# A change to a kernel

A Trainium2 kernel in Tile. Each change is traced through the code before it is run; then its result is given, and at the end why.

## The inputs

From the reference program:

~~~python
D_MODEL = 1024
BATCH = 1
SEQ = 256
DEPTH = 1
ATT_HEADS = 8
ATT_HEAD_DIM = 128
ATT_WIDTH = ATT_HEADS * ATT_HEAD_DIM
MOBA_BLOCK = 256
MOBA_TOPK = 3
Q_CHUNK = 128
ROPE_THETA = 500000.0
ROPE_DIM = ATT_HEAD_DIM // 4
GDN_HEADS = 8
GDN_KDIM = 128
GDN_VDIM = 128
GDN_KWIDTH = GDN_HEADS * GDN_KDIM
GDN_VWIDTH = GDN_HEADS * GDN_VDIM
CONV_WIDTH = 4
GDN_CHUNK = 64
EPS = 1e-6
NEG = -1e30
IN_SPLITS = [ATT_WIDTH, ATT_WIDTH, ATT_WIDTH, ATT_WIDTH,
             GDN_KWIDTH, GDN_KWIDTH, GDN_VWIDTH, GDN_VWIDTH,
             GDN_HEADS, GDN_HEADS,
             D_MODEL, D_MODEL]
IN_COLS = int(sum(IN_SPLITS))
IN_OFFSETS = [int(o) for o in np.cumsum(IN_SPLITS)[:-1]]
PLE_DIM = 256
MLA_HEADS = 8
MLA_NOPE_DIM = 64
MLA_ROPE_DIM = 32
MLA_V_DIM = 64
Q_LORA_RANK = 384
KV_LORA_RANK = 256
SB_HEADS = 8
SB_HEAD_DIM = 64
MLA_WIDTH = MLA_HEADS * MLA_V_DIM
SB_WIDTH = SB_HEADS * SB_HEAD_DIM
MIX_WIDTH = MLA_WIDTH + SB_WIDTH
ROPE_THETA_2 = 10000.0
Q_BLOCK = 128
def setup_inputs(seed=0):
    out = dict(first_inputs(seed))
    for name, value in second_inputs(seed + 1).items():
        if name != "x":
            out[name + "_2"] = value
    return out
def setup_inputs(seed=0):
    import zlib
    import numpy as np
    out = dict(_drawn_inputs(seed))
    spreads = {}
    factors = {'b_router_2': 2.797, 'b_gu_2': 8.0, 'b_dn_2': 8.0, 'g_ple_2': 22.497}
    for name, (base, spread) in spreads.items():
        noise = np.random.default_rng([zlib.crc32(name.encode()), seed]).standard_normal(out[name].shape)
        drawn = base * np.exp(spread * noise) if base else spread * noise
        out[name] = __import__('jax').numpy.asarray(drawn.astype(out[name].dtype))
    for name, factor in factors.items():
        out[name] = (out[name] * factor).astype(out[name].dtype)
    return out
~~~

## The kernel

This version passes the check below. Parts that the changes do not touch are left out, as marked.

~~~python
from contextlib import ExitStack
import concourse.bass as bass
import concourse.tile as tile
from concourse import mybir
from concourse._compat import with_exitstack
F32 = mybir.dt.float32
F32R = mybir.dt.float32r
I32 = mybir.dt.int32
U32 = mybir.dt.uint32
AF = mybir.ActivationFunctionType
ALU = mybir.AluOpType
AX = mybir.AxisListType
P = 128
S = 256
D = 1024
# ... lines 16 to 18 left out
def _consts():
# ... lines 20 to 31 left out
    for s in LEVELS:
        even = np.array([j for j in range(P) if (j // s) % 2 == 0])[None, :]
        lv.append((r // s == even // s + 1))
# ... lines 35 to 43 left out
    cols["iota"] = np.broadcast_to(c[:, :64], (P, 64))
    cols["fold"] = (r % 64) == np.arange(64)[None, :]
    cols["nhalf"] = np.full((P, 16), -0.5)
    off, at = {}, 0
# ... lines 48 to 54 left out
def tile_net(ctx: ExitStack, tc: tile.TileContext, a: dict, dbg=None):
    nc = tc.nc
    V, A, G, T, SY = nc.vector, nc.scalar, nc.gpsimd, nc.tensor, nc.sync
    dbg = dbg or {}
    cst = ctx.enter_context(tc.tile_pool(name="cst", bufs=1))
    st = ctx.enter_context(tc.tile_pool(name="st", bufs=1))
# ... lines 61 to 67 left out
    RAW, HL = 3, 2
    raws = [(st, RAW)]
    count = [0]
    def load(src, kc, n, pool=None):
        if pool is None:
            i = count[0] % sum(n_ for _, n_ in raws)
            count[0] += 1
            pool, nb = raws[0] if i < raws[0][1] else raws[1]
        else:
            pool, nb = pool
        raw = pool.tile([P, 2048], F32, name="raw", bufs=nb)
        SY.dma_start(raw[:, :kc * n].rearrange("p (k n) -> p k n", k=kc), src.rearrange("(k p) n -> p k n", p=P))
        return raw
    def piece(src, kc, n, raw=None):
        if raw is None:
            raw = load(src, kc, n)
        hi = st.tile([P, 2048], F32R, name="whi", bufs=HL)
        lo = st.tile([P, 2048], F32R, name="wlo", bufs=HL)
        m = kc * n
        split(hi[:, :m], lo[:, :m], raw[:, :m])
        v = lambda t: t[:, :m].rearrange("p (k n) -> p k n", k=kc)
        return v(hi), v(lo)
    def proj_rows(pp, w, W, xh, xl, evac):
        pcs = []
        for i in range(4):
            nh, k0 = i // 2, (i % 2) * 4
            src = W[k0 * P:(k0 + 4) * P, nh * 512:(nh + 1) * 512]
            if i < 2:
                hi, lo = piece(src, 4, 512)
                pcs.append([(hi[:, k], lo[:, k]) for k in range(4)])
            else:
                raw = load(src, 4, 512)
                pcs.append([])
                for q in range(2):
                    h_ = w.tile([P, 2, 512], F32R, name="w4")
                    l_ = w.tile([P, 2, 512], F32R, name="w4")
                    split(h_, l_, raw[:, q * 1024:(q + 1) * 1024].rearrange("p (k n) -> p k n", k=2))
                    pcs[-1] += [(h_[:, k], l_[:, k]) for k in range(2)]
        for t in range(2):
            ts = slice(t * P, (t + 1) * P)
            for nh in range(2):
                ps = pp.tile([P, 512], F32, name="pm")
                for k in range(8):
                    hi, lo = pcs[2 * nh + k // 4][k % 4]
                    T.matmul(ps, xh[:, k, ts], hi, start=k == 0, stop=False)
                    T.matmul(ps, xh[:, k, ts], lo, start=False, stop=False)
                    T.matmul(ps, xl[:, k, ts], hi, start=False, stop=k == 7)
                evac(t, nh, ps)
    def proj_tok_g(pp, w, xh, xl, nk, n, evac):
        ps = [pp.tile([P, 512], F32, name="pm") for _ in range(2)]
        step = min(nk, 2048 // n)
        for k0 in range(0, nk, step):
            kc = min(step, nk - k0)
            hi, lo = piece(w[k0 * P:(k0 + kc) * P], kc, n)
            for t in range(2):
                ts = slice(t * P, (t + 1) * P)
                for k in range(kc):
                    first, last = k0 + k == 0, k0 + k == nk - 1
                    T.matmul(ps[t][:, :n], xh[:, k0 + k, ts], hi[:, k], start=first, stop=False)
                    T.matmul(ps[t][:, :n], xh[:, k0 + k, ts], lo[:, k], start=False, stop=False)
                    T.matmul(ps[t][:, :n], xl[:, k0 + k, ts], hi[:, k], start=False, stop=last)
                    yield 3 * n / 2400.0
        for t in range(2):
            evac(t, ps[t][:, :n])
        yield 0.0
    def proj_T_g(pp, w, xh, xl, nk, evac):
        ps = [pp.tile([P, 512], F32, name="pm") for _ in range(2)]
        for k0 in range(0, nk, 4):
            hi, lo = piece(w[k0 * P:(k0 + 4) * P], 4, 512)
            for b in range(2):
                for j in range(2):
                    ns = slice((2 * b + j) * P, (2 * b + j + 1) * P)
                    o = ps[b][:, j * 256:(j + 1) * 256]
                    for k in range(4):
                        first = k0 + k == 0 and j == 0
                        last = k0 + k == nk - 1 and j == 1
                        T.matmul(o, hi[:, k, ns], xh[:, k0 + k], start=first, stop=False)
                        T.matmul(o, hi[:, k, ns], xl[:, k0 + k], start=False, stop=False)
                        T.matmul(o, lo[:, k, ns], xh[:, k0 + k], start=False, stop=last)
                    yield 1.3
        for b in range(2):
            evac(b, ps[b].rearrange("p (j t) -> p j t", j=2))
        yield 0.0
    def drain(g):
        for _ in g:
            pass
    def proj_tok(*x):
# ... lines 155 to 161 stand in the diff
            for g in gens:
                for r in g:
                    alive.append(g)
                    break
            gens = alive
            t = 0.0
            while fill is not None and (t < per or not gens):
                r = next(fill, None)
                if r is None:
                    fill = None
                elif isinstance(r, float):
                    t += r
                else:
                    gens.append(r)
            if fill is None and not gens:
                return
    class Pool:
        def __init__(self, pool, **bufs):
            self.pool, self.bufs = pool, bufs
        def tile(self, shape, dt, name):
            return self.pool.tile(shape, dt, name=name, bufs=self.bufs[name])
    class Pair:
        def __init__(self, w):
            self.t = [w.tile([P, 4, S], F32R, name="w4") for _ in range(2)]
        def __getitem__(self, key):
            _, c, sl = key if len(key) == 3 else (*key, slice(None))
            return self.t[c // 4][:, c % 4, sl]
        def part(self, c0, n, sl=slice(None)):
            assert c0 // 4 == (c0 + n - 1) // 4
            return self.t[c0 // 4][:, c0 % 4:c0 % 4 + n, sl]
    class View:
        def __init__(self, pair, c0):
            self.p, self.c0 = pair, c0
        def __getitem__(self, key):
            return self.p[(key[0], key[1] + self.c0) + tuple(key[2:])]
    def rsqrt(ss, n, scale, eps, name):
        t = sm.tile([P, 16], F32, name="rs_t")
        r = sm.tile([P, 16], F32, name=name)
        V.tensor_scalar(t[:, :n], ss, scale, eps, ALU.mult, ALU.add)
        G.tensor_tensor(r[:, :n], t[:, :n], cc("nhalf")[:, :n], ALU.pow)
        return r
    def transpose(out, in_):
        k = in_.shape[0]
        T.transpose(out, in_, ident[:k, :k])
    def bc(ap, n):
        return ap[:, :, None].broadcast_to([ap.shape[0], ap.shape[1], n])
    def bm(ap, n):
        return ap[:, None, :].broadcast_to([ap.shape[0], n, ap.shape[1]])
    def split(hi, lo, src):
        A.copy(hi, src)
        V.tensor_sub(lo, src, hi.bitcast(F32))
    rows = [("pre_norm_w", 8), ("conv_w", 96), ("gdn_norm_w", 1), ("g_cq_2", 3), ("g_ckv_2", 2),
            ("g_out_mla_2", 4), ("g_out_sb_2", 4), ("g_attn_2", 8)]
    at, voff = 0, {}
    vr = cst.tile([P, P], F32, name="vrow0")
    for n, k in rows:
        voff[n] = at
        src = a[n]
        src = src.rearrange("o t (c p) -> (o t c) p", p=P) if n == "conv_w" else src.rearrange("o (c p) -> (o c) p", p=P)
        SY.dma_start(vr[at:at + k], src)
        at += k
    nrow = at
    vr2 = cst.tile([8, P], F32, name="vrow1")
    SY.dma_start(vr2, a["g_ple_2"].rearrange("o (c p) -> (o c) p", p=P))
    vT = cst.tile([P, 136], F32, name="vT")
    def vec(n, i=0):
        o = 128 if n == "g_ple_2" else voff[n]
        return vT[:, o + i:o + i + 1]
    def vecs(n, i, k):
        o = 128 if n == "g_ple_2" else voff[n]
        return vT[:, o + i:o + i + k]
    hres = cst.tile([P, 2, D], F32, name="hres")
    def norm_T(wk, pm, x, gname, xh, xl):
        for t in range(2):
            ss = sm.tile([P, 1], F32, name="n_ss")
            u = wk.tile([P, D], F32, name="w4")
            A.activation(u, x[:, t], AF.Square, accum_out=ss)
            r = rsqrt(ss, 1, 1.0 / D, EPS, "n_r")
            V.tensor_scalar(u, x[:, t], r[:, :1], None, ALU.mult)
            for b in range(2):
                ps = pm.tile([P, 4, P], F32, name="pm")
# ... lines 243 to 246 left out
                ts = slice(t * P, (t + 1) * P)
                split(xh.part(4 * b, 4, ts), xl.part(4 * b, 4, ts), uT)
    def softmax_T(wk, pm, heads, qT, kT, scale, normalise, res):
# ... lines 250 to 252 left out
        for t in range(2):
            pr = (p0, p1)[t]
            kn = (t + 1) * P
            per = 4 // (t + 1)
            ssum = sm.tile([P, 4], F32, name="sf_s")
            mx = sm.tile([P, 4], F32, name="sf_m")
            for b in range(t + 1):
                ps = pm.tile([P, per, kn], F32, name="pm")
                for j in range(per):
                    h = heads[b * per + j]
                    T.matmul(ps[:, j], qT(h)[:, t * P:(t + 1) * P], kT(h)[:, :kn], start=True, stop=True)
                V.tensor_tensor(pr[:, b * per:(b + 1) * per, :kn], ps, bm(cc("cneg")[:, 256 - kn:], per), ALU.add)
# ... lines 265 to 267 left out
            for j in range(4):
                A.activation(pr[:, j, :kn], pr[:, j, :kn], AF.Exp, bias=mx[:, j:j + 1], scale=scale,
# ... lines 270 to 274 left out
        PT = []
        dst = [wk.tile([P, 4, P], F32, name="w2") for _ in range(3)]
        for i, (pr, k0) in enumerate(((p0, 0), (p1, 0), (p1, P))):
            ps = pm.tile([P, 4, P], F32, name="pm")
            for j in range(4):
                transpose(ps[:, j], pr[:, j, k0:k0 + P])
            A.copy(dst[i], ps)
            PT.append(dst[i])
            yield 0.0
        res.append((PT, rsum))
    def rope(wk, dst, src, cos2, sin2, nh):
        t1 = sm.tile([P, 8, 32], F32, name="rp1", bufs=2)[:, :nh]
        t2 = sm.tile([P, 8, 32], F32, name="rp2", bufs=2)[:, :nh]
        V.tensor_tensor(t1, src, bm(cos2, nh), ALU.mult)
        V.tensor_tensor(t2[:, :, 0:16], src[:, :, 16:32], bm(sin2[:, 0:16], nh), ALU.mult)
        V.tensor_tensor(t2[:, :, 16:32], src[:, :, 0:16], bm(sin2[:, 16:32], nh), ALU.mult)
# ... lines 291 to 299 left out
    V.tensor_tensor(ang, bc(posf, 16), bm(cc("inv2"), 2), ALU.mult)
# ... lines 301 to 321 left out
    with ExitStack() as c1:
        wk = c1.enter_context(tc.tile_pool(name="wk", bufs=1))
        pp = c1.enter_context(tc.tile_pool(name="pp", bufs=4, space=bass.MemoryType.PSUM))
        pm = c1.enter_context(tc.tile_pool(name="ps", bufs=4, space=bass.MemoryType.PSUM))
# ... lines 326 to 330 left out
        ps = pm.tile([P, 256], F32, name="pm")
# ... lines 332 to 360 left out
        A.activation(sp, sp, AF.Exp, scale=-1.0)
        A.activation(sp, sp, AF.Ln, bias=1.0)
        V.scalar_tensor_tensor(gg, gg, 0.0, sp, ALU.max, ALU.add)
        V.scalar_tensor_tensor(gg, gg, -1.0, bm(ea, 2), ALU.mult, ALU.mult)
        ps = pm.tile([P, 4, 8], F32, name="pm")
# ... lines 366 to 374 left out
        def conv_half(hh, res):
            for i in range(3):
                cv = w.tile([P, 4, S], F32, name="w4")
                def ev(b, ps, i=i, cv=cv):
                    xpad = wk.tile([P, 2, 260], F32, name="xpad", bufs=2)
                    V.memset(xpad[:, :, 0:3], 0.0)
                    A.copy(xpad[:, :, 3:259], ps)
# ... lines 382 to 394 left out
                res.append(cv)
        oTb = [None, None]
        def four(f):
            ps = pm.tile([P, 4, P], F32, name="pm")
# ... lines 399 to 403 left out
        def gdn_half(hh, cq, ck, cv):
            hs = slice(hh * 4, hh * 4 + 4)
            KQ = [w.tile([P, 4, 2, P], F32, name="w4") for _ in range(2)]
# ... lines 407 to 410 left out
            for t in range(2):
                ts = slice(t * P, (t + 1) * P)
# ... lines 413 to 418 left out
                V.tensor_tensor(dm, dm, bm(uinc, 4), ALU.mult)
                yield 0.0
                tk = {}
                for nm, src, sc in (("q", cq, P ** -0.5), ("k", ck, None)):
                    dst = tk[nm] = w.tile([P, 4, P], F32, name="w2")
                    ps = four(lambda j, o: transpose(o, src[:, j, ts]))
# ... lines 425 to 434 left out
                V.tensor_tensor(kb, tk["k"], bc(bet[:, t, hs], P), ALU.mult)
                if t == 0:
                    V.tensor_tensor(kdec, tk["k"], bc(kdf[:, hs], P), ALU.mult)
                ps = four(lambda j, o: transpose(o, cv[:, j, ts]))
                V.tensor_tensor(vb[:, t], ps, bc(hbet[:, t, hs], P), ALU.mult)
                yield 0.0
                for src, dst in ((tk["k"], KT[:, :, ts]), (kb, KQ[t][:, :, 0]), (tk["q"], KQ[t][:, :, 1])):
                    ps = four(lambda j, o: transpose(o, src[:, j]))
                    A.copy(dst, ps)
# ... lines 444 to 446 left out
                    ps = pm.tile([P, 2, 2, P], F32, name="pm")
# ... lines 448 to 451 left out
                MT.append(mq[:, :, 0])
                QK.append(mq[:, :, 1])
                tt = w.tile([P, 4, P], F32, name="w2")
                V.tensor_tensor(tt, MT[t], bm(cc("nm1t"), 4), ALU.mult)
                V.tensor_tensor(tt, tt, bm(ident, 4), ALU.add)
# ... lines 457 to 459 left out
                A.copy(tn, ps)
                TT.append(tt)
                Ts.append(tn)
                yield 0.0
            for li, s in enumerate(LEVELS):
                ev = [Ts[t].rearrange("p h (b o s) -> p h b o s", o=2, s=s)[:, :, :, 0] for t in range(2)]
                ys, pss = [], []
                for t in range(2):
                    ps = pm.tile([P, 4, 64], F32, name="pm")
# ... lines 469 to 471 left out
                    V.tensor_tensor(y, ps, bm(cc("levels")[:, li * 64:(li + 1) * 64], 4), ALU.mult)
                    ys.append(y)
                yield 0.0
                for t in range(2):
                    ps = pm.tile([P, 4, 64], F32, name="pm")
                    for j in range(4):
                        T.matmul(ps[:, j], TT[t][:, j], ys[t][:, j], start=True, stop=True)
                    V.tensor_tensor(ev[t], ev[t], ps.rearrange("p h (b s) -> p h b s", s=s), ALU.subtract)
                yield 0.0
                for t in range(2):
                    ps = four(lambda j, o: transpose(o, Ts[t][:, j]))
                    tt = w.tile([P, 4, P], F32, name="w2")
                    A.copy(tt, ps)
                    TT[t] = tt
                yield 0.0
            vn = [w.tile([P, 4, P], F32, name="w2") for _ in range(2)]
            st_ = w.tile([P, 4, P], F32, name="w2")
            ps = heads4(lambda j: TT[0][:, j], lambda j: vb[:, 0, j])
            A.copy(vn[0], ps)
            yield 0.0
            ps = heads4(lambda j: kdec[:, j], lambda j: vn[0][:, j])
            A.copy(st_, ps)
# ... lines 494 to 496 left out
            A.copy(o[:, 0], ps)
# ... lines 498 to 504 left out
            A.copy(vn[1], ps)
            ps = heads4(lambda j: KQ[1][:, j, 1], lambda j: st_[:, j])
            V.tensor_tensor(o[:, 1], ps, bc(expG[:, 1, hs], P), ALU.mult)
# ... lines 508 to 525 left out
        def attn_proj(hh, tok):
            for i, nm in enumerate("qkv"):
                z = w.tile([P, 2, 4, P], F32, name="w4")
                def ev(t, ps, z=z, nm=nm):
                    p3 = ps.rearrange("p (h d) -> p h d", h=4)
                    A.copy(z[:, t], p3)
# ... lines 532 to 537 left out
        def attn_half(hh, tok):
            qk = {}
            for nm in "qk":
                d = w.tile([P, 4, S], F32, name="w4")
                for t in range(2):
                    ps = four(lambda j, o: transpose(o, tok[nm][:, t, j]))
                    A.copy(d[:, :, t * P:(t + 1) * P], ps)
                qk[nm] = d
                yield 0.0
            res = []
            yield from softmax_T(w, pm, range(4), lambda h: qk["q"][:, h], lambda h: qk["k"][:, h], P ** -0.5, True, res)
            PT, _ = res[0]
# ... lines 550 to 555 left out
            ps = pm.tile([P, 4, P], F32, name="pm")
# ... lines 557 to 561 left out
        def z_half(base, hh, res):
# ... lines 563 to 568 left out
            res.append(sz)
        def gate_half(br, hh, res):
# ... lines 571 to 575 left out
            res.append(gt)
        sza, szb, gates = [], [], []
        def fill():
# ... lines 579 to 595 left out
        together(fill(), [])
# ... lines 597 to 599 left out
        mg = [w.tile([P, 4, S], F32, name="w4") for _ in range(2)]
        for br, (sz, wn) in enumerate(((sza, "w_branch_a"), (szb, "w_branch_b"))):
# ... lines 602 to 621 left out
        pnw = w.tile([P, D], F32, name="w4")
        SY.dma_start(pnw, a["post_norm_w"].broadcast_to([P, D]))
        oo = [w.tile([P, D], F32, name="w4") for _ in range(2)]
        ssq = sm.tile([P, 2, 2], F32, name="po_ss")
        def ev(t, nh, ps):
            o = oo[t][:, nh * 512:nh * 512 + 512]
            A.copy(o, ps)
# ... lines 629 to 634 left out
            r = rsqrt(s1, 1, 1.0 / D, EPS, "n_r")
# ... lines 636 to 642 left out
    pv = keep.tile([P, 2, D], F32, name="pv")
    mh, ml = Pair(keep), Pair(keep)
    with ExitStack() as c2:
        wk = c2.enter_context(tc.tile_pool(name="wk2", bufs=1))
        pp = c2.enter_context(tc.tile_pool(name="pp2", bufs=4, space=bass.MemoryType.PSUM))
        pm = c2.enter_context(tc.tile_pool(name="ps2", bufs=4, space=bass.MemoryType.PSUM))
# ... lines 649 to 659 left out
        qtok = [w.tile([P, 8, 96], F32, name="w4") for _ in range(2)]
        ktok = [w.tile([P, 8, 96], F32, name="w4") for _ in range(2)]
# ... lines 662 to 664 left out
        def latent(src, n, c0_, gname):
            for t in range(2):
                ts = slice(t * P, (t + 1) * P)
# ... lines 668 to 672 left out
                A.activation(sq[:, :n], src[:, t, :n], AF.Square, accum_out=ss)
                r = rsqrt(ss, 1, 1.0 / n, EPS, "n_r")
                V.tensor_scalar(sq[:, :n], src[:, t, :n], r[:, :1], None, ALU.mult)
                yield 0.0
                m = n // P
                ps = pm.tile([P, 4, P], F32, name="pm")
# ... lines 679 to 684 left out
        def lora(g):
            def ev(t, ps):
                p3 = ps.rearrange("p (h d) -> p h d", h=4)
                q3 = qtok[t][:, 4 * g:4 * g + 4]
                A.copy(q3[:, :, 0:64], p3[:, :, 0:64])
                rope(w, q3[:, :, 64:96], p3[:, :, 64:96], c2f[:, t], s2f[:, t], 4)
            yield from proj_tok_g(pp, a["w_uq_2"][0][:, g * 384:(g + 1) * 384], lh, ll, 3, 384, ev)
            def ev2(t, ps):
                p3 = ps.rearrange("p (h d) -> p h d", h=4)
                A.copy(ktok[t][:, 4 * g:4 * g + 4, 0:64], p3[:, :, 0:64])
                A.copy(vm[:, t, 4 * g:4 * g + 4], p3[:, :, 64:128])
            yield from proj_tok_g(pp, a["w_ukv_2"][0][:, g * 512:(g + 1) * 512], View(lh, 4), View(ll, 4), 2, 512, ev2)
        def mla(g):
            qT = w.tile([P, 4, S], F32, name="w4")
            kT = w.tile([P, 4, S], F32, name="w4")
            for src, dst in ((qtok, qT), (ktok, kT)):
                for t in range(2):
                    ps = pm.tile([P, 4, P], F32, name="pm")
                    for j in range(4):
                        transpose(ps[:96, j], src[t][:, 4 * g + j])
                    A.copy(dst[:96, :, t * P:(t + 1) * P], ps[:96])
                yield 0.0
            res = []
            yield from softmax_T(w, pm, range(4), lambda h: qT[:96, h], lambda h: kT[:96, h], 96 ** -0.5, False, res)
            PT, rsum = res[0]
            for t in range(2):
                ps = pm.tile([P, 4, 64], F32, name="pm")
# ... lines 712 to 717 left out
        def stick(g, qsT, ksT, vs):
# ... lines 719 to 723 left out
            for par in range(2):
                rs = slice(64 * par, 64 * par + 64)
                z0 = pm.tile([P, 2, S], F32, name="pm")
                z1 = pm.tile([P, 2, P], F32, name="pm")
# ... lines 728 to 730 left out
                hs = slice(2 * par, 2 * par + 2)
                for z, sp, ls in ((z0, sp0[:, hs], ls0[:, hs]), (z1, sp1[:, hs], ls1[:, hs])):
# ... lines 733 to 737 left out
                    parts.append((sp, ls, zz))
                yield 0.0
            for ls in (ls0, ls1):
                A.activation(ls, ls, AF.Ln, bias=1.0)
# ... lines 742 to 744 left out
            V.tensor_tensor(sp0[:, :, 0:P], sp0[:, :, 0:P], bm(ustr, 4), ALU.mult)
            V.tensor_tensor(sp1, sp1, bm(ustr, 4), ALU.mult)
            yield 0.0
            for b in range(2):
                ps = pm.tile([P, 2, S], F32, name="pm")
# ... lines 750 to 754 left out
            ps = pm.tile([P, 4, P], F32, name="pm")
# ... lines 756 to 759 left out
            V.tensor_tensor(ls0[:, :, 0:P], ls0[:, :, 0:P], bm(ustr, 4), ALU.mult)
            V.tensor_tensor(ls1, ls1, bm(ustr, 4), ALU.mult)
            yield 0.0
            for t in range(2):
                ps = pm.tile([P, 4, 64], F32, name="pm")
                for j in range(4):
                    hs = slice((4 * g + j) * 64, (4 * g + j) * 64 + 64)
                    i = 2 * (j % 2) + j // 2
                    T.matmul(ps[:, j], ls0[:, i, t * P:(t + 1) * P], vs[:, 0, hs], start=True, stop=t == 0)
                    if t:
                        T.matmul(ps[:, j], ls1[:, i], vs[:, 1, hs], start=False, stop=True)
                A.copy(osb[:, t, 4 * g:4 * g + 4], ps)
                yield 0.0
        def fill2():
            yield from proj_tok_g(pp, w_in2[:, 0:384], xh, xl, 8, 384, lambda t, ps: A.copy(cq[:, t], ps))
            yield latent(cq, 384, 0, "g_cq_2")
            yield from proj_tok_g(pp, w_in2[:, 384:672], xh, xl, 8, 288, lambda t, ps: A.copy(ckv[:, t], ps))
# ... lines 777 to 780 left out
            yield from proj_T_g(pp, w_in2[:, 672:1184], xh, xl, 8, lambda b, ps: A.copy(qsT[:, 2 * b:2 * b + 2], ps))
            yield from lora(0)
            yield mla(0)
            yield from proj_T_g(pp, w_in2[:, 1184:1696], xh, xl, 8, lambda b, ps: A.copy(ksT[:, 2 * b:2 * b + 2], ps))
            yield from lora(1)
            yield mla(1)
            yield from proj_tok_g(pp, w_in2[:, 1696:2208], xh, xl, 8, 512, lambda t, ps: A.copy(vs[:, t], ps))
# ... lines 788 to 792 left out
            ps = pm.tile([P, 2, 2, P], F32, name="pm")
# ... lines 794 to 800 left out
            for nh in range(2):
                yield from proj_tok_g(pp, a["w_ple_proj_2"][0][:, nh * 512:nh * 512 + 512], qh, ql, 2, 512,
                                      lambda t, ps, nh=nh: A.copy(pv[:, t, nh * 512:nh * 512 + 512], ps))
        together(fill2(), [])
        for t in range(2):
            ts = slice(t * P, (t + 1) * P)
            for src, c0_, gname in ((om, 0, "g_out_mla_2"), (osb, 4, "g_out_sb_2")):
                sf = src[:, t].rearrange("p h d -> p (h d)")
# ... lines 809 to 813 left out
                ps = pm.tile([P, 4, P], F32, name="pm")
# ... lines 815 to 819 left out
    raw2 = ctx.enter_context(tc.tile_pool(name="raw2", bufs=1))
    raws.append((raw2, 5))
# ... lines 822 to 833 left out
    with ExitStack() as c3:
# ... lines 835 to 847 left out
        uh = [keep.tile([P, D], F32R, name="w4") for _ in range(2)]
        ul = [keep.tile([P, D], F32R, name="w4") for _ in range(2)]
        iota = cc("iota")
        iota32 = iota[:, 0:32]
        iota16 = iota[:, 0:16]
        with ExitStack() as c4:
            wk = c4.enter_context(tc.tile_pool(name="wk3", bufs=1))
# ... lines 855 to 859 left out
            gmo = wk.tile([P, D], F32, name="gmo")
            SY.dma_start(gmo, a["g_moe_2"].broadcast_to([P, D]))
            m8 = [wk.tile([P, 8], F32, name="m8", bufs=2) for _ in range(2)]
            lgs = []
            us = []
            for t in range(2):
                u = wk.tile([P, D], F32, name="u", bufs=2)
# ... lines 867 to 869 left out
                r = rsqrt(ss, 1, 1.0 / D, EPS, "n_r")
                for b in range(2):
                    hs = slice(b * 512, b * 512 + 512)
                    V.scalar_tensor_tensor(u[:, hs], hres[:, t, hs], r[:, :1], gmo[:, hs], ALU.mult, ALU.mult)
                    ps = pm.tile([P, 4, P], F32, name="pm")
                    for j in range(4):
                        transpose(ps[:, j], u[:, (4 * b + j) * P:(4 * b + j + 1) * P])
                    A.copy(uT[:, 4 * b:4 * b + 4], ps)
                lg = wk.tile([P, NE], F32, name="lg", bufs=2)
                ps = pm.tile([P, NE], F32, name="pm")
                for k in range(8):
                    T.matmul(ps, uT[:, k], wr[:, k], start=k == 0, stop=k == 7)
                V.tensor_tensor(lg, ps, brt, ALU.add)
                i8 = wk.tile([P, 8], U32, name="i8", bufs=2)
                f8 = wk.tile([P, 8], F32, name="f8", bufs=2)
                V.max(m8[t], lg)
                V.max_index(i8, m8[t], lg)
                V.tensor_copy(f8, i8)
                V.tensor_scalar(sel[:, t], iota32, f8[:, 0:1], None, ALU.is_equal)
                for k in range(1, 4):
                    V.scalar_tensor_tensor(sel[:, t], iota32, f8[:, k:k + 1], sel[:, t], ALU.is_equal, ALU.add)
                lgs.append(lg)
                us.append(u)
                split(uh[t], ul[t], u)
            ps = pm.tile([P, 3, NE], F32, name="pm")
            T.matmul(ps[:, 0], ustr, sel[:, 0], start=True, stop=True)
            T.matmul(ps[:, 1], ones, sel[:, 0], start=True, stop=False)
            T.matmul(ps[:, 1], ustr, sel[:, 1], start=False, stop=True)
            T.matmul(ps[:, 2], ones, sel[:, 0], start=True, stop=False)
            T.matmul(ps[:, 2], ones, sel[:, 1], start=False, stop=True)
            V.scalar_tensor_tensor(selp, ps[:, 0:2], 1.0, sel, ALU.add, ALU.mult)
            V.tensor_scalar(vm_, selp, -1.0, None, ALU.add)
            cnt = wk.tile([P, NE], F32, name="cnt")
            V.tensor_copy(cnt, ps[:, 2])
            for t in range(2):
                nm = wk.tile([P, 1], F32, name="nm", bufs=2)
                lg = lgs[t]
                V.tensor_scalar(nm, m8[t][:, 0:1], -1.0, None, ALU.mult)
                A.activation(lg, lg, AF.Exp, bias=nm)
                V.tensor_tensor(lg, lg, sel[:, t], ALU.mult)
                sg = wk.tile([P, 1], F32, name="sg", bufs=2)
                V.tensor_reduce(sg, lg, AX.X, ALU.add)
                V.reciprocal(sg, sg)
                V.tensor_scalar(gate[:, t], lg, sg, None, ALU.mult)
            for g in range(4):
                br = wk.tile([P, P], F32, name="br", bufs=2)
                SY.dma_start(br, a["b_gu_2"][0].rearrange("e (c p) -> (e c) p", p=P)[g * P:(g + 1) * P])
                ps = pm.tile([P, P], F32, name="pm")
                transpose(ps, br)
                A.copy(bguT[:, g * 8:(g + 1) * 8].rearrange("p e c -> p (e c)"), ps)
            V.tensor_scalar(ov, cnt, 64.0, None, ALU.is_gt)
            V.scalar_tensor_tensor(ov, cnt, 128.0, ov, ALU.is_gt, ALU.add)
            V.scalar_tensor_tensor(ov, cnt, 192.0, ov, ALU.is_gt, ALU.add)
            cs = [ce, wk.tile([P, NE], F32, name="cs")]
            V.tensor_copy(cs[1], ov)
            for i in range(5):
                s_, d_ = cs[(i + 1) % 2], cs[i % 2]
                n = 1 << i
                V.tensor_copy(d_[:, :n], s_[:, :n])
                V.tensor_tensor(d_[:, n:], s_[:, n:], s_[:, :NE - n], ALU.add)
            V.tensor_copy(novi, ce[:, NE - 1:NE])
            V.tensor_tensor(st0, ce, ov, ALU.subtract)
            o0 = wk.tile([P, NE], F32, name="o0")
            e0_ = wk.tile([P, 1], F32, name="e0_")
            x0 = wk.tile([P, NE], F32, name="x0", bufs=2)
            V.tensor_scalar(o0, st0, 0.0, None, ALU.is_equal)
            V.scalar_tensor_tensor(o0, ce, 0.0, o0, ALU.is_gt, ALU.mult)
            V.tensor_tensor(x0, o0, ov, ALU.mult)
            V.tensor_scalar(o0, x0, 0.0, None, ALU.is_gt)
            V.tensor_tensor(x0, o0, iota32, ALU.mult)
            V.tensor_reduce(e0_, x0, AX.X, ALU.add)
            V.tensor_copy(eidi, e0_)
            for t in range(2):
                x0 = wk.tile([P, NE], F32, name="x0", bufs=2)
                V.tensor_tensor(x0, o0, selp[:, t], ALU.mult)
                V.tensor_reduce(vo[:, t:t + 1], x0, AX.X, ALU.add)
                x0 = wk.tile([P, NE], F32, name="x0", bufs=2)
                V.tensor_tensor(x0, o0, gate[:, t], ALU.mult)
                V.tensor_reduce(go[:, t:t + 1], x0, AX.X, ALU.add)
            V.tensor_scalar(vo, vo, -65.0, None, ALU.add)
        wk = c3.enter_context(tc.tile_pool(name="wk4", bufs=1))
        ph = c3.enter_context(tc.tile_pool(name="ph", bufs=4, space=bass.MemoryType.PSUM))
# ... lines 952 to 963 stand in the diff
                for c_ in range(2):
                    ds_ = slice((2 * b + c_) * P, (2 * b + c_ + 1) * P)
                    for hl, uu in enumerate((uh, ul)):
                        for t in range(2):
# ... lines 968 to 1001 stand in the diff
                    T.matmul(ps[:, c_], hs[i][:, c_ * P:(c_ + 1) * P], cc("fold"), start=True, stop=True)
# ... lines 1003 to 1008 stand in the diff
            A.activation(sg, g, AF.Sigmoid, scale=1.702)
# ... lines 1010 to 1033 stand in the diff
                    ps = pm.tile([P, 512], F32, name="pm")
                    for i, (y, dg) in enumerate(zip(ys, dgs)):
# ... lines 1036 to 1041 stand in the diff
            ps = pm.tile([P, 16], F32, name="pm")
            transpose(ps, br)
            bi = wk.tile([P, 16], F32, name="bie")
            V.tensor_copy(bi, ps)
            return bi
        def blk(e):
            return dict(v=lambda t: vm_[:, t, e:e + 1], g=lambda t: gate[:, t, e:e + 1], bias=lambda: bguT[:, e],
                        up=lambda k: wgu[e * D + k * P:e * D + (k + 1) * P],
                        down=lambda q: wdn[e * D + 2 * q * P:e * D + (2 * q + 2) * P])
# ... lines 1051 to 1082 stand in the diff
            V.tensor_copy(gT[:NE], ps[:NE])
            for t in range(2):
                for nh in range(2):
                    ns = slice(nh * 512, nh * 512 + 512)
# ... lines 1087 to 1093 stand in the diff
                    ji = wk.tile([P, 2], I32, name="ji")
                    cur = wk.tile([P, 2, 2], F32, name="cur")
                    oh = wk.tile([P, NE], F32, name="oh")
                    x1 = wk.tile([P, NE], F32, name="x1")
                    bs = wk.tile([P, 2], F32, name="bs")
                    jf = wk.tile([P, 1], F32, name="jf")
                    V.tensor_copy(jf, iota16[:, bass.ds(jv, 1)])
                    V.tensor_scalar(x1, st0, jf, None, ALU.is_le)
                    V.scalar_tensor_tensor(oh, ce, jf, x1, ALU.is_gt, ALU.mult)
                    V.tensor_scalar(x1, st0, jf, -64.0, ALU.subtract, ALU.mult)
                    V.tensor_scalar(x1, x1, 65.0, None, ALU.add)
                    V.tensor_tensor(x1, x1, oh, ALU.mult)
                    V.tensor_reduce(bs[:, 0:1], x1, AX.X, ALU.add)
                    V.tensor_tensor(x1, oh, iota32, ALU.mult)
                    V.tensor_reduce(bs[:, 1:2], x1, AX.X, ALU.add)
                    V.tensor_copy(ji, bs)
                    for t in range(2):
                        V.tensor_tensor(x1, oh, selp[:, t], ALU.mult)
                        V.tensor_reduce(cur[:, 0, t:t + 1], x1, AX.X, ALU.add)
                        V.tensor_tensor(x1, oh, gate[:, t], ALU.mult)
# ... lines 1114 to 1123 stand in the diff
    with ExitStack() as c5:
        wk = c5.enter_context(tc.tile_pool(name="wk5", bufs=1))
        pm = pp = c5.enter_context(tc.tile_pool(name="ps5", bufs=8, space=bass.MemoryType.PSUM))
        w = Pool(wk, w4=13, w2=2)
        gf = wk.tile([P, D], F32, name="gf")
        SY.dma_start(gf, a["g_final_2"][None, :].broadcast_to([P, D]))
        xh = Pair(w)
        xl = Pair(w)
        norm_T(w, pm, hres, "g_ple_2", xh, xl)
        ssq = sm.tile([P, 2, 2], F32, name="po_ss")
        def ev(t, nh, ps):
            ns = slice(nh * 512, nh * 512 + 512)
            o = hres[:, t, ns]
            sg = wk.tile([P, 512], F32, name="sg", bufs=2)
            A.activation(sg, ps, AF.Sigmoid)
            V.tensor_tensor(sg, sg, pv[:, t, ns], ALU.mult)
            V.tensor_tensor(o, o, sg, ALU.add)
            A.activation(sg, o, AF.Square, accum_out=ssq[:, t, nh:nh + 1])
            if nh == 0:
                return
            s1 = sm.tile([P, 1], F32, name="po_s1")
            V.tensor_tensor(s1, ssq[:, t, 0:1], ssq[:, t, 1:2], ALU.add)
            r = rsqrt(s1, 1, 1.0 / D, EPS, "n_r")
            V.scalar_tensor_tensor(hres[:, t], hres[:, t], r[:, :1], gf, ALU.mult, ALU.mult)
            SY.dma_start(a["out"][0, t * P:(t + 1) * P], hres[:, t])
        proj_rows(pp, w, a["w_ple_gate_2"][0], xh, xl, ev)
_INS = ["x", "pre_norm_w", "w_in", "conv_w", "a_log", "dt_bias", "gdn_norm_w", "w_branch_a", "w_branch_b", "w_out",
        "post_norm_w", "p_2", "positions_2", "w_in_2", "g_attn_2", "g_cq_2", "w_uq_2", "g_ckv_2", "w_ukv_2",
        "g_out_mla_2", "g_out_sb_2", "w_o_2", "g_moe_2", "w_router_2", "b_router_2", "w_gu_2", "b_gu_2", "w_dn_2",
        "b_dn_2", "g_ple_2", "w_ple_gate_2", "w_ple_proj_2", "g_final_2"]
def kernel(**inputs):
    import numpy as np
    import concourse.bacc as bacc
    from concourse.bass_utils import run_bass_kernel_spmd
    nc = bacc.Bacc("TRN2", target_bir_lowering=False, num_devices=1)
    arrays, aps = {}, {}
    for name in _INS + ["const"]:
        v = np.ascontiguousarray(_CARR if name == "const" else inputs[name])
        arrays[f"in_{name}_dram"] = v
        aps[name] = nc.dram_tensor(f"in_{name}_dram", v.shape, mybir.dt.from_np(v.dtype), kind="ExternalInput").ap()
    aps["out"] = nc.dram_tensor("out_0_dram", (1, S, D), F32, kind="ExternalOutput").ap()
    with tile.TileContext(nc) as tc:
        tile_net(tc, aps)
    r = run_bass_kernel_spmd(nc, [arrays], core_ids=[0])
    return r.results[0]["out_0_dram"]
~~~

## The check

Each version is built for the chip and then run in the instruction-level simulator with its race detector on. The run must end, and the outputs must be finite and agree with the reference within bounds. A version can fail by a data race, a semaphore race, a deadlock, NaN or inf, wrong values, a read of memory that it has not written, or a refusal by the build. The simulator fills memory that was never written with NaN and refuses most reads of bytes that still belong to an earlier tile. Tile gives a tile its slot at its first write; tiles of one tag take their slots in the order in which the code first writes them, while other ready work may be reordered; a deadlock over slots is found when the kernel is built. The race detector takes semaphore waits and drains, with what follows from them, as order. Queue order serves between TensorE's matmuls and transposes, except in the row-tile case below; on another engine it does not order a compute instruction's write after an earlier compute instruction's read, whatever the distance. It also counts as data races, when nothing orders them, two engines on one PSUM bank and 32-partition quadrant, reads included; two matmuls from different row tiles of one tiling mode into one bank and quadrant; and two Pool instructions in which different Q7 cores both read or both write the same 16 partitions, the cores being counted from each operand's start partition. A wait on an engine's compute instruction covers its earlier compute instructions. Most reads of SBUF or PSUM bytes last written under another tensor's name are refused, padding included.

## Change 1, to the kernel above

~~~diff
--- before.py
+++ after.py
@@ -155,7 +155,7 @@
         drain(proj_tok_g(*x))
     def proj_T(*x):
         drain(proj_T_g(*x))
-    def together(fill, gens, per=2.5):
+    def together(fill, gens, per=3.0):
         gens = list(gens)
         while True:
             alive = []
@@ -952,12 +952,12 @@
         pm = c3.enter_context(tc.tile_pool(name="pm4", bufs=4, space=bass.MemoryType.PSUM))
         wgu = a["w_gu_2"].rearrange("o e d f -> (o e d) f")
         wdn = a["w_dn_2"].rearrange("o e d f -> (o e d) f")
-        def gather(vcols):
-            nb = len(vcols)
+        def gather(bs):
+            nb = len(bs)
             dd = wk.tile([P, 2, 2, 64], F32R, name="dd", bufs=2)
             for t in range(2):
                 for i in range(nb):
-                    V.tensor_scalar(dd[:, t, i], iota, vcols[i](t), None, ALU.is_equal)
+                    V.tensor_scalar(dd[:, t, i], iota, bs[i]["v"](t), None, ALU.is_equal)
             xs = wk.tile([P, 8, 2, 2, 64], F32R, name="xs", bufs=2)
             for b in range(4):
                 ps = pm.tile([P, 2, 2, 2, 64], F32, name="pm")
@@ -968,34 +968,24 @@
                             T.matmul(ps[:, c_, hl, :nb], uu[t][:, ds_], dd[:, t, :nb], start=t == 0, stop=t == 1)
                 for i in range(nb):
                     A.copy(xs[:, 2 * b:2 * b + 2, i], ps[:, :, :, i])
-            return [xs[:, :, i].rearrange("p c l s -> p c (l s)") for i in range(nb)]
-        def scatter_rows(vcol, gcol):
+                yield
+            for i in range(nb):
+                bs[i]["xs"] = xs[:, :, i].rearrange("p c l s -> p c (l s)")
+        def scatter_rows(b):
             dg = wk.tile([P, 2, 2, 64], F32, name="dg", bufs=2)
             for t in range(2):
-                V.tensor_scalar(dg[:, t], bm(iota, 2), vcol(t), gcol(t), ALU.is_equal, ALU.mult)
+                V.tensor_scalar(dg[:, t], bm(iota, 2), b["v"](t), b["g"](t), ALU.is_equal, ALU.mult)
+            yield
             ps = pm.tile([P, 2, P], F32, name="pm")
             for t in range(2):
                 transpose(ps[:, t], dg[:, t].rearrange("p a s -> p (a s)"))
-            dgT = wk.tile([P, 2, P], F32, name="dgT", bufs=3)
+            dgT = wk.tile([P, 2, P], F32, name="dgT", bufs=5)
             A.copy(dgT, ps)
-            return dgT
-        def up(rgu, xs):
-            hp = [ph.tile([P, 512], F32, name="ph") for _ in range(4)]
-            for k in range(8):
-                hi, lo = piece(rgu(k), 1, 2048)
-                for n in range(4):
-                    ns = slice(n * 512, n * 512 + 512)
-                    T.matmul(hp[n], xs[:, k], hi[:, 0, ns], start=k == 0, stop=False)
-                    T.matmul(hp[n], xs[:, k], lo[:, 0, ns], start=False, stop=k == 7)
-            res = []
-            for i in range(2):
-                hs = wk.tile([P, D], F32, name="hs", bufs=2)
-                for n in range(2):
-                    A.copy(hs[:, n * 512:n * 512 + 512], hp[2 * i + n])
-                res.append(hs)
-            return res
-        def swiglu(hs, bias):
+            b["dg"] = dgT
+            yield
+        def swiglu(hs, bias, b):
             gl = []
+            bias = bias()
             for i in range(2):
                 ps = pm.tile([P, 8, 64], F32, name="pm")
                 for c_ in range(8):
@@ -1003,6 +993,7 @@
                 g = wk.tile([P, 8, 64], F32, name="sw", bufs=4)
                 V.tensor_tensor(g, ps, bc(bias[:, i * 8:i * 8 + 8], 64), ALU.add)
                 gl.append(g)
+                yield
             g, l = gl
             sg = wk.tile([P, 8, 64], F32, name="sw", bufs=4)
             V.tensor_scalar(g, g, 7.0, None, ALU.min)
@@ -1010,24 +1001,12 @@
             V.tensor_scalar(l, l, 7.0, -7.0, ALU.min, ALU.max)
             V.tensor_tensor(g, g, sg, ALU.mult)
             V.scalar_tensor_tensor(g, l, 1.0, g, ALU.add, ALU.mult)
+            yield
             act = wk.tile([P, 8, 2, 64], F32R, name="act", bufs=2)
             split(act[:, :, 0], act[:, :, 1], g)
-            return act
-        def down(rdn, act):
-            yp = [pm.tile([P, 512], F32, name="pm") for _ in range(2)]
-            for q in range(4):
-                hi, lo = piece(rdn(q), 2, 1024)
-                for k in range(2):
-                    aw = act[:, 2 * q + k].rearrange("p l s -> p (l s)")
-                    for n in range(2):
-                        ns = slice(n * 512, n * 512 + 512)
-                        T.matmul(yp[n], aw, hi[:, k, ns], start=q + k == 0, stop=False)
-                        T.matmul(yp[n], aw, lo[:, k, ns], start=False, stop=q == 3 and k == 1)
-            y = wk.tile([P, D], F32, name="y", bufs=2)
-            for n in range(2):
-                A.copy(y[:, n * 512:n * 512 + 512], yp[n])
-            return y
-        def combine(ys, dgs):
+            b["act"] = act
+        def combine(bs):
+            ys, dgs = [b["y"] for b in bs], [b["dg"] for b in bs]
             for t in range(2):
                 for nh in range(2):
                     ns = slice(nh * 512, nh * 512 + 512)
@@ -1036,6 +1015,7 @@
                         T.matmul(ps, dg[:, t], y[:, ns], start=i == 0, stop=i == len(ys) - 1)
                     o = hres[:, t, ns]
                     V.tensor_tensor(o, o, ps, ALU.add)
+                    yield
         def bias_of(ev):
             br = wk.tile([16, P], F32, name="bre")
             SY.dma_start(br, a["b_gu_2"][0].rearrange("e (c p) -> e c p", p=P)[bass.ds(ev, 1)].rearrange("o c p -> (o c) p"))
@@ -1051,32 +1031,95 @@
         def dyn(v, g, ev):
             return dict(v=v, g=g, bias=lambda: bias_of(ev), up=lambda k: wgu[bass.ds(ev * D + k * P, P)],
                         down=lambda q: wdn[bass.ds(ev * D + q * 2 * P, 2 * P)])
-        def run(blocks, hooks):
-            todo = None
+        def run(blocks, more=None, hook=None):
+            nb = len(blocks)
+            order = []
+            for i in range(nb + 1):
+                if i < nb:
+                    order += [(blocks[i]["up"](k), 1, 2048) for k in range(8)]
+                if i:
+                    order += [(blocks[i - 1]["down"](q), 2, 1024) for q in range(4)]
+            order = iter(order)
+            ready = []
+            def nxt():
+                if ready:
+                    raw, kc, n = ready.pop(0)
+                else:
+                    src, kc, n = next(order)
+                    raw = load(src, kc, n)
+                return piece(None, kc, n, raw)
+            chores = []
+            def chore():
+                while chores:
+                    try:
+                        next(chores[0])
+                        return
+                    except StopIteration:
+                        chores.pop(0)
+            def flush():
+                while chores:
+                    chore()
+            chores += [gather(blocks[0:2]), scatter_rows(blocks[0])]
+            flush()
             done = []
-            for i, b in enumerate(blocks):
-                if i == 0:
-                    nxt = gather([q["v"] for q in blocks[0:2]])
-                if i % 2 == 0:
-                    xs = nxt
-                b["dg"] = scatter_rows(b["v"], b["g"])
-                hs = up(b["up"], xs[i % 2])
-                if i % 2 and i + 1 < len(blocks):
-                    nxt = gather([q["v"] for q in blocks[i + 1:i + 3]])
-                if todo:
-                    done.append((down(todo[1]["down"], todo[0]), todo[1]["dg"]))
-                if len(done) == 2:
-                    combine(*zip(*done))
-                    done.clear()
-                todo = (swiglu(hs, b["bias"]()), b)
-                if i in hooks:
-                    hooks[i]()
-            done.append((down(todo[1]["down"], todo[0]), todo[1]["dg"]))
-            combine(*zip(*done))
+            for i in range(nb + 1):
+                if i < nb:
+                    b = blocks[i]
+                    hp = [ph.tile([P, 512], F32, name="ph") for _ in range(4)]
+                    for k in range(8):
+                        hi, lo = nxt()
+                        for n in range(4):
+                            ns = slice(n * 512, n * 512 + 512)
+                            T.matmul(hp[n], b["xs"][:, k], hi[:, 0, ns], start=k == 0, stop=False)
+                            T.matmul(hp[n], b["xs"][:, k], lo[:, 0, ns], start=False, stop=k == 7)
+                        chore()
+                    flush()
+                    hs = []
+                    for g in range(2):
+                        hs.append(wk.tile([P, D], F32, name="hs", bufs=2))
+                        for n in range(2):
+                            A.copy(hs[g][:, n * 512:n * 512 + 512], hp[2 * g + n])
+                    chores.append(swiglu(hs, b["bias"], b))
+                if i:
+                    b = blocks[i - 1]
+                    flush_ = i == nb
+                    if flush_:
+                        flush()
+                    yp = [pm.tile([P, 512], F32, name="pm") for _ in range(2)]
+                    for q in range(4):
+                        hi, lo = nxt()
+                        for k in range(2):
+                            aw = b["act"][:, 2 * q + k].rearrange("p l s -> p (l s)")
+                            for n in range(2):
+                                ns = slice(n * 512, n * 512 + 512)
+                                T.matmul(yp[n], aw, hi[:, k, ns], start=q + k == 0, stop=False)
+                                T.matmul(yp[n], aw, lo[:, k, ns], start=False, stop=q == 3 and k == 1)
+                        chore()
+                    b["y"] = wk.tile([P, D], F32, name="y", bufs=2)
+                    for n in range(2):
+                        A.copy(b["y"][:, n * 512:n * 512 + 512], yp[n])
+                    done.append(b)
+                if len(done) == 2 or i == nb:
+                    chores.append(combine(done))
+                    done = []
+                if i + 1 < nb:
+                    chores.append(scatter_rows(blocks[i + 1]))
+                if i % 2 == 0 and i + 2 < nb:
+                    chores.append(gather(blocks[i + 2:i + 4]))
+                if more and i in more:
+                    chores.append(more[i]())
+                if hook and i == hook[0]:
+                    flush()
+                    for _ in range(HOLD):
+                        src, kc, n = next(order)
+                        ready.append((load(src, kc, n, (raw2, 5)), kc, n))
+                    hook[1]()
+                    count[0] = 0
+            flush()
         def biases():
             bdn = wk.tile([P, D], F32, name="y", bufs=2)
             SY.dma_start(bdn[:NE], a["b_dn_2"][0])
-            gT = wk.tile([P, 2, P], F32, name="dgT", bufs=3)
+            gT = wk.tile([P, 2, P], F32, name="dgT", bufs=5)
             ps = pm.tile([P, 2, P], F32, name="pm")
             for t in range(2):
                 transpose(ps[:NE, t], gate[:, t])
@@ -1087,7 +1130,11 @@
                     ps = pm.tile([P, 512], F32, name="pm")
                     T.matmul(ps, gT[:NE, t], bdn[:NE, ns], start=True, stop=True)
                     V.tensor_tensor(hres[:, t, ns], hres[:, t, ns], ps, ALU.add)
+                    yield
+        HOLD = 5
         def further():
+            both = raws[:]
+            raws[:] = both[:1]
             nov = nc.values_load(novi[0:1, 0:1], min_val=0, max_val=NJ)
             with tc.If(nov > 1):
                 with tc.For_i(1, nov) as jv:
@@ -1114,10 +1161,11 @@
                         V.tensor_reduce(cur[:, 1, t:t + 1], x1, AX.X, ALU.add)
                     V.tensor_scalar(cur[:, 0], cur[:, 0], bs[:, 0:1], None, ALU.subtract)
                     ej = nc.values_load(ji[0:1, 1:2], engines=[mybir.EngineType.SP], min_val=0, max_val=NE - 1)
-                    run([dyn(lambda t: cur[:, 0, t:t + 1], lambda t: cur[:, 1, t:t + 1], ej)], {})
+                    run([dyn(lambda t: cur[:, 0, t:t + 1], lambda t: cur[:, 1, t:t + 1], ej)])
+            raws[:] = both
         ev = nc.values_load(eidi[0:1, 0:1], engines=[mybir.EngineType.SP], min_val=0, max_val=NE - 1)
         blocks = [blk(e) for e in range(NE)] + [dyn(lambda t: vo[:, t:t + 1], lambda t: go[:, t:t + 1], ev)]
-        run(blocks, {2: biases, 4: further})
+        run(blocks, {2: biases}, (7, further))
     if "h3" in dbg:
         SY.dma_start(dbg["h3"].rearrange("(t p) d -> p t d", p=P), hres)
         return
~~~

### Trace

1. The hunks, in the order of the diff.
 - `together(..., per=3.0)`: more projection work is emitted per round, so the order of tiles and accesses in phases 1 and 2 moves.
 - `gather(bs)`: a generator that writes `bs[i]["xs"]` at its end. Tags `dd`, `xs` (2 each), `pm`.
 - `scatter_rows(b)`: a generator that writes `b["dg"]`. Tag `dgT` goes from 3 to 5.
 - `up` and `down` are removed and inlined in `run`. `ph`, `hs`, `y` and two `pm` banks are touched.
 - `swiglu(hs, bias, b)`: a generator that writes `b["act"]`. Tags `sw` (4), `act` (2).
 - `combine(bs)` and `biases`: generators. `pm`, `hres`, and for `biases` also `y` and `dgT`.
 - `run`: an `order` iterator, `ready`, `chores`, and a hook after block 7 that preloads 5 `raw` tiles into `raw2`.
 - `further`: `raws` is cut to the `st` entry during the loop, then restored.

2. `per=3.0`: can a reader be emitted before its writer? The tight case is `latent`, which writes `lh`, against `lora`, which reads it. The cq projection has 16 yields of 3*384/2400 = 0.48. Rounds 1 and 2 take 7 each. Round 3 takes 2 (0.96), spawns latent(cq), then takes 6 of 0.36 to reach 3.12. Latent(cq) makes its first step. Round 4 takes 9 more of 0.36, and it steps twice. Round 5 takes the last 0.36, passes lines 777 to 780 (left out; the second latent presumably starts there), then takes three of 1.3. Latent(cq) is at 3, latent(ckv) at 1. Round 6 takes three of 1.3, giving 4 and 2. Round 7 takes two of 1.3, then 0.48 of `lora(0)`, which reads `lh` after 4 steps of latent(cq).

3. `latent` shows one `yield` per `t`; lines 679 to 684 may hold one more. With two per `t`, the writes stand in steps 2 and 4, so cq is complete in time. After round 7 latent(ckv) is at 3. Round 8 takes the remaining five of 0.48, then the first 0.64 of the ukv projection, which reads only t=0, written in step 2. Round 9 reads t=1 after step 4. The margin is thin but holds on this count. The left-out lines keep it from being certain.

4. `per` and slots: fewer steps of the consumers per unit of projection make more `w4` tiles live together. `fill` (579 to 595) and the `w4` counts of phases 1 and 2 are left out, so no peak can be formed. In PSUM, projections take two `pp` tiles and consumers take `pm` tiles, from separate pools, so that interleaving cannot trap a bank. The SBUF side remains a residual risk.

5. Does the order of weights match its use? `order` holds, for each i, up(i) k=0..7 and then down(i-1) q=0..3. The main loop calls `nxt()` in the same order: i=0 takes 8, i=1 takes 8 and 4, i=33 takes down(32) only. With nb=1, i=0 takes 8 and i=1 takes 4. The shapes (1, 2048) and (2, 1024) both make 2048 columns, the width of `raw`. `piece(None, kc, n, raw)` skips the load. The dynamic slices are built early, but `ev` is loaded before `run` and `ej` inside the loop body before its `run`, so each value exists.

6. Is `b["xs"]` set before up(b)? `chores += [gather(blocks[0:2]), ...]; flush()` covers 0 and 1. At i=0 gather(2,3) is queued and flushed inside i=1, before up(2). At i=6 gather(8,9) is queued and flushed inside i=7. At i=30 `blocks[32:34]` is one block, nb=1 in `gather`, done in i=31. For `xs` slots: gather(4,5) runs during up(3), when (2,3) is live and (0,1) was last read in up(1). Two suffice.

7. Is `b["act"]` set before down(b)? swiglu(0) is queued at i=0 and flushed in up(1). For i≥1 the queue is empty after `flush()`, so the four `chore()` calls of the down loop step only swiglu(i): first half, second half, gate arithmetic, then `split` with StopIteration. The fourth call assigns `b["act"]`. The parameter `b` keeps block i although `run` rebinds its own `b` to block i-1. `act` holds i-1 and i, two slots. The new `hs` list is a new object, and the old swiglu has finished before the new `hs` tiles are written.

8. PSUM in that interleave. In down, `yp` holds two `pm` banks over all q, and swiglu uses one at a time, read by `V.tensor_tensor` before its yield; `bias_of` also adds one at a time. Peak is 4 even if two are in flight. In up, `hp` holds the four `ph` banks and the chores use `pm`; every chore evacuates its bank within the step that writes it. Accumulation groups in other banks are untouched, since the Trainium skill's page on PSUM limits a `first_mm` clear to the bank and quadrants written. No deadlock appears.

9. `y` has 2 slots. y(0) comes at i=1 and y(1) at i=2, then combine(0,1) is queued. It is emitted in up(3) before `biases` takes a `y` for `bdn`, and both are flushed before y(2). y(3) at i=4 comes after the last read of `bdn`. At the end y(30), y(31) are combined by the `flush_` branch at i=33 before y(32). The single combine(32) is queued by `i == nb` and flushed.

10. The hook at i=7. `flush()` finishes scatter(8). Live across the loop: y(6), act(7), xs(8,9), and `dgT` for 6, 7, 8. The loop body adds one `y` (2 of 2), one `act` (2 of 2), one `xs` (2 of 2), one `dgT` (4 of 5). Is there a second `y` in the body? nb=1 gives `b["y"]` once. `hs`, `sw`, `ph` and `pm` have no later readers from outside. The old count of 3 for `dgT` would have been short, and 5 covers it.

11. The held loads. Five go to `(raw2, 5)`, whose earlier tiles were all split before the hook. Inside `further`, `raws` has one entry, so `count[0] % 3` always selects `st`, and no loop load wants a held slot. Afterwards `ready` is popped first for up(8) k=0..4. Then `count[0] = 0` sends three loads to `st`, and the next to `raw2`, after readers of the held tiles have been emitted. If the loop is skipped, the same holds. Held DMAs crossing the loop need their completion waits; Tile generates these from the read in `split`. The Trainium skill's DMA page requires the full completion count before reading, and that dependency is an ordinary traced one.

12. Names and arithmetic. `HOLD = 5` and `raw2` are bound before `run` is called. `combine(done)` gets the old list since `done = []` rebinds rather than clears. The bias thunk is called once, in swiglu. `hres` sums move in order only. Space: `dgT` grows by two tiles of 1024 bytes, 2 KiB per partition; the total cannot be formed from the printed lines. New operands keep their engines and dtypes; Pool gets no new instruction.

13. Weighing. No fault is found on the printed lines. The remaining risks are the moved interleave from `per=3.0`, partly behind left-out lines, and the 2 KiB. The riskiest new accesses are the five raw tiles kept over the loop, closed by `raws[:] = both[:1]` and `ready.pop(0)`, together with y(6), closed by the single `y` in the body. The forecast is a pass.

Verdict before the run: it passes the check (chance of passing: 80 in 100).

### Result

The version passed the check.

## Why change 1 passed

A near version deadlocked:

~~~text
DeadlockException: Deadlock detected!
Tile raw_8182 (needed by I-8183, InstDMACopy from kernel.py::79) is waiting for a slot of tag 'raw' (without tag= or offset=, a tile's tag is its name) of pool 'raw2' (bufs=5); all of that tag's slots are held by raw_7712, raw_7714, raw_7716, raw_7718, raw_7720.
Tile xs_7787 (needed by I-7736, BassTileConditionalBlock from kernel.py::1139) is waiting for a slot of tag 'xs' (without tag= or offset=, a tile's tag is its name) of pool 'wk4' (bufs=2); all of that tag's slots are held by xs_7259, xs_7667.
If the tiles on a line above must be live at the same time, raise bufs= for their tag or give some of them another tag.
[cut]
~~~

From that version to this one:

~~~diff
--- before.py
+++ after.py
@@ -156,5 +156,5 @@
     def proj_T(*x):
         drain(proj_T_g(*x))
-    def together(fill, gens, per=2.5):
+    def together(fill, gens, per=3.0):
         gens = list(gens)
         while True:
@@ -1166,5 +1166,5 @@
         ev = nc.values_load(eidi[0:1, 0:1], engines=[mybir.EngineType.SP], min_val=0, max_val=NE - 1)
         blocks = [blk(e) for e in range(NE)] + [dyn(lambda t: vo[:, t:t + 1], lambda t: go[:, t:t + 1], ev)]
-        run(blocks, {2: biases}, (6, further))
+        run(blocks, {2: biases}, (7, further))
     if "h3" in dbg:
         SY.dma_start(dbg["h3"].rearrange("(t p) d -> p t d", p=P), hres)
~~~

The place that the near version broke is the pair of `xs` tiles around the hook, and `run(blocks, {2: biases}, (7, further))` keeps it right. `xs` has `bufs=2`, and one tile serves two blocks. `gather(blocks[i + 2:i + 4])` is queued at even i.

With the hook at 6, the `flush()` in front of `hook[1]()` emits gather(8,9). xs(6,7) is still to be read by up(7), after the conditional block. Both slots are therefore held across the block, and the `gather` in its body needs a third.

The near version's message shows this: the `BassTileConditionalBlock` needs xs_7787 while xs_7259 and xs_7667 hold the tag. These two are likely the tiles of blocks (6,7) and (8,9). The raw_8182 line is likely a consequence: five preloaded tiles fill `raw2`, and the `split` calls that read them come after the blocked conditional.

With the hook at 7, up(7) has made the last read of xs(6,7). Only xs(8,9) crosses the block, and the body takes the other slot.

The deciding rule comes from the code and the message: for a tag with tiles live across the block and not used in it, those tiles plus the tiles first written in it must fit `bufs`. The near version gives no program, so nothing reaches a chip.

The trace in hindsight. The forecast was right. Step 10 decided it: "xs(8,9)" live, and the body's `xs` "(2 of 2)". Step 6 gives the matching order.

Step 2 is false: "Rounds 1 and 2 take 7 each." `gens` starts empty and the test is `t < per or not gens`, so round 1 takes all 16 yields and spawns latent(cq). If the unprinted lines only spawn latent(ckv), `lora(0)` first reads `lh` in round 6, after 5 steps of latent(cq), not "after 4 steps".

Step 3 inherits this: "Round 9 reads t=1 after step 4" should be round 7, on that assumption. Steps 2 to 4 rested on left-out lines. The pass settles their doubts about order and slots, and the 2 KiB of step 12, for the build and simulator.

To carry over. When a hook with a conditional or loop block is placed in a pipelined schedule, take each tag that has tiles written before the block and read after it but not in it, count those tiles, add those that the body reads or writes, and compare with `bufs`, at the exact iteration chosen.
